# A change to a kernel

A Trainium2 kernel in raw Bass. Each change is traced through the code before it is run; then its result is given, and at the end why.

## The inputs

From the reference program:

~~~python
D_MODEL = 1024
BATCH = 1
SEQ = 1024
DEPTH = 1
HEAD_DIM = 64
Q_BLOCK = 128
NSA_HEADS = 8
NSA_KV = 1
NSA_GROUP = NSA_HEADS // NSA_KV
CMP_STRIDE = 16
CMP_LEN = 2 * CMP_STRIDE
CMP_HID = 256
SEL_BLOCK = 64
SEL_TOPK = 8
NSA_WINDOW = 512
SB_HEADS = 4
SWA_HEADS = 4
SWA_KV = 2
SWA_GROUP = SWA_HEADS // SWA_KV
SWA_WINDOW = 128
N_EXPERTS = 16
N_GROUPS = 4
EXPERTS_PER_GROUP = N_EXPERTS // N_GROUPS
TOP_K = 2
D_EXPERT = D_MODEL // 2
MOE_BLOCK = 512
N_BRANCH = 3
EPS = 1e-6
NEG = -1e30
BIG = 1e30
A_WIDTH = NSA_HEADS * HEAD_DIM
B_WIDTH = SB_HEADS * HEAD_DIM
C_WIDTH = SWA_HEADS * HEAD_DIM
IN_WIDTHS = (A_WIDTH, 6 * NSA_KV * HEAD_DIM, 3 * NSA_HEADS, 3 * B_WIDTH, C_WIDTH, 2 * SWA_KV * HEAD_DIM, N_BRANCH * D_MODEL)
N_IN = sum(IN_WIDTHS)
kernel_name = "hybrid_nsa_stickbreak_swa_moe"
f32 = jnp.float32
_drawn_inputs = setup_inputs
def setup_inputs(seed: int = 0) -> dict:
    key = jax.random.key(seed)
    ks = jax.random.split(key, 27)
    nrm = lambda k, shape, s: jax.random.normal(k, shape, f32) * s
    L, D, HD = DEPTH, D_MODEL, HEAD_DIM
    return {
        "x": nrm(ks[0], (BATCH, SEQ, D), 1.0),
        "c": nrm(ks[1], (BATCH, D), 1.0),
        "w_ada": nrm(ks[2], (L, D, 6 * D), 0.5 * D ** -0.5),
        "b_ada": nrm(ks[3], (L, 6 * D), 0.02),
        "g_norm_mix": 1.0 + nrm(ks[4], (L, D), 0.02),
        "g_norm_moe": 1.0 + nrm(ks[5], (L, D), 0.02),
        "w_in": nrm(ks[6], (L, D, N_IN), D ** -0.5),
        "cmp_pe_k": nrm(ks[7], (L, CMP_LEN, HD), 0.02),
        "cmp_w1_k": nrm(ks[8], (L, CMP_LEN * HD, CMP_HID), (CMP_LEN * HD) ** -0.5),
        "cmp_w2_k": nrm(ks[9], (L, CMP_HID, HD), CMP_HID ** -0.5),
        "cmp_pe_v": nrm(ks[10], (L, CMP_LEN, HD), 0.02),
        "cmp_w1_v": nrm(ks[11], (L, CMP_LEN * HD, CMP_HID), (CMP_LEN * HD) ** -0.5),
        "cmp_w2_v": nrm(ks[12], (L, CMP_HID, HD), CMP_HID ** -0.5),
        "nsa_q_gain": 1.0 + nrm(ks[13], (L, HD), 0.02),
        "nsa_k_gain": 1.0 + nrm(ks[14], (L, 3, HD), 0.02),
        "swa_q_gain": 1.0 + nrm(ks[15], (L, HD), 0.02),
        "swa_k_gain": 1.0 + nrm(ks[16], (L, HD), 0.02),
        "swa_sinks": nrm(ks[17], (L, SWA_HEADS), 1.0),
        "w_branch_a": nrm(ks[18], (L, A_WIDTH, D), A_WIDTH ** -0.5),
        "w_branch_b": nrm(ks[19], (L, B_WIDTH, D), B_WIDTH ** -0.5),
        "w_branch_c": nrm(ks[20], (L, C_WIDTH, D), C_WIDTH ** -0.5),
        "w_out": nrm(ks[21], (L, D, D), D ** -0.5),
        "w_router": nrm(ks[22], (D, N_EXPERTS), D ** -0.5),
        "router_bias": nrm(ks[23], (N_EXPERTS,), 0.01),
        "w_exp_gate": nrm(ks[24], (L, N_EXPERTS, D, D_EXPERT), D ** -0.5),
        "w_exp_up": nrm(ks[25], (L, N_EXPERTS, D, D_EXPERT), D ** -0.5),
        "w_exp_down": nrm(ks[26], (L, N_EXPERTS, D_EXPERT, D), D_EXPERT ** -0.5),
    }
def setup_inputs(seed=0):
    import zlib
    import numpy as np
    out = dict(_drawn_inputs(seed))
    spreads = {}
    factors = {'g_norm_mix': 6.001,
     'g_norm_moe': 2.734,
     'cmp_pe_k': 8.0,
     'cmp_w2_k': 2.855,
     'cmp_pe_v': 8.0,
     'nsa_q_gain': 8.0,
     'nsa_k_gain': 8.0,
     'swa_q_gain': 6.429,
     'swa_k_gain': 6.577,
     'swa_sinks': 187.451}
    for name, (base, spread) in spreads.items():
        noise = np.random.default_rng([zlib.crc32(name.encode()), seed]).standard_normal(out[name].shape)
        drawn = base * np.exp(spread * noise) if base else spread * noise
        out[name] = __import__('jax').numpy.asarray(drawn.astype(out[name].dtype))
    for name, factor in factors.items():
        out[name] = (out[name] * factor).astype(out[name].dtype)
    return out
~~~

## The kernel

This version passes the check below. Parts that the changes do not touch are left out, as marked.

~~~python
from contextlib import ExitStack
import numpy as np
import concourse.bass as bass
from concourse import mybir
ALU = mybir.AluOpType
ACT = mybir.ActivationFunctionType
AX = mybir.AxisListType
F32 = mybir.dt.float32
F32R = mybir.dt.float32r
BF16 = mybir.dt.bfloat16
I32 = mybir.dt.int32
U32 = mybir.dt.uint32
P = 128
BANK = 512
HD = 64
EPS = 1e-6
MASKED = -1e30
NSA_H, SB_H, SWA_H = 8, 4, 4
CMP_STRIDE, CMP_LEN, CMP_HID = 16, 32, 256
SEL_BLOCK, SEL_TOPK, NSA_WINDOW = 64, 8, 512
N_GROUPS = 4
ROW_POS, ROW_SEL, AUG = 64, 96, 112
GELU_C = 1.5957691216057308
FORCE, TAKEN, TAKEN_MIN = 1e30, 3e30, 2.5e30
SLOT = 4096
# ... lines 26 to 32 left out
        self.eng, self.sem, self.n = eng, sem, 0
# ... lines 34 to 38 left out
def hybrid_trunk(nc, x, c, w_ada, b_ada, g_norm_mix, g_norm_moe, w_in, cmp_pe_k, cmp_w1_k, cmp_w2_k, cmp_pe_v,
                 cmp_w1_v, cmp_w2_v, nsa_q_gain, nsa_k_gain, swa_q_gain, swa_k_gain, swa_sinks, w_branch_a,
                 w_branch_b, w_branch_c, w_out, w_router, router_bias, w_exp_gate, w_exp_up, w_exp_down, out):
    _, T, D = x.shape
    NT, NK = T // P, D // P
    NE, DE = w_exp_gate.shape[1], w_exp_gate.shape[3]
    A_W, B_W, C_W = NSA_H * HD, SB_H * HD, SWA_H * HD
    NC = T // CMP_STRIDE - 1
# ... lines 47 to 54 left out
    x2d = x.rearrange("b t d -> (b t) d")
    out2d = out.rearrange("b t d -> (b t) d")
# ... lines 57 to 59 left out
    with ctx:
        def sb(name, shape, dt=F32):
            return ctx.enter_context(nc.sbuf_tensor(name, shape, dt))
# ... lines 63 to 66 left out
        def sem(name):
            return ctx.enter_context(nc.semaphore(name))
        arena = [twice(f"arena{i}", [P, 2 * SLOT]) for i in range(3)]
        def part_of(i, a=0, b=SLOT, r=0):
            return arena[i // 2][r][:, i % 2 * SLOT + a:i % 2 * SLOT + b]
# ... lines 72 to 84 left out
        bc, bc_r = twice("bc", [P, 8 * T])
        qbT, kbT, qcT, kcT = (bc[:, 2 * T * i:2 * T * (i + 1)].rearrange("p (g t) -> p g t", g=2) for i in range(4))
        ga_bc, gm_bc = sb("ga_bc", [P, D]), sb("gm_bc", [P, D])
# ... lines 88 to 90 left out
        swa_bias = sb("swa_bias", [P, SWA_H, 2 * P])
# ... lines 92 to 104 left out
        psum = ctx.enter_context(nc.psum_tensor("psum", [P, 8, BANK], F32))
# ... lines 106 to 224 left out
        before = None
# ... lines 226 to 251 left out
                s["T"].append(slots[tile0]["cmp"])
# ... lines 253 to 331 left out
        GATE_BANK = psum[:, 3, :]
        gate_w = [part_of(0, i * NK * P, (i + 1) * NK * P).rearrange("p (k n) -> p k n", k=NK) for i in range(3)]
        z_stage = [part_of(0, 3 * NK * P + i * BANK, 3 * NK * P + (i + 1) * BANK) for i in range(2)]
        gate_in, branch_in = [sem(f"gate_in{i}") for i in range(3)], [sem(f"branch_in{i}") for i in range(2)]
        g_full, z_ok = sem("g_full"), sem("z_ok")
        z_out, z_in = [sem("z_out0"), sem("z_out1")], [sem("z_in0"), sem("z_in1")]
# ... lines 338 to 340 left out
        def branch_w(m):
            a = m % 4 * NK * P
            return part_of(4 + m // 4, a, a + NK * P).rearrange("p (k n) -> p k n", k=NK)
        def z_group(m):
            return part_of(2 + m % 2, 0, 6 * BANK)
        oT = heads[:, :].rearrange("p (n k t) -> p n k t", n=NT, k=NK)
        yT = bc[:, :].rearrange("p (k t) -> p k t", k=NK)
        x1 = heads[:, :].rearrange("p (n d) -> p n d", n=NT)
        gated = kv[:, 2 * BANK:3 * BANK]
        xr = [kv[:, (2 + i) * D:(3 + i) * D] for i in range(2)]
# ... lines 351 to 361 stand in the diff
            "out_full", "x1_ok", "x1_sq", "x1_rstd", "xn2_ok", "xn2_out", "xn2T_full", "h2T_act", "h2T_dve", "rt_full"))
        wr_in = sem("wr_in")
        mod_rows, mod_rows_act, x1_out = sem("mod_rows"), sem("mod_rows_act"), sem("x1_out")
        a2_bc, b2_bc = kv[:, 0:D], kv[:, D:2 * D]
        route = [kv[:, i * P:(i + 1) * P] for i in range(12)]
        r3 = [r.rearrange("p (n e) -> p n e", n=NT) for r in route]
        iota_e, iota_m = sb("iota_e", [P, NE]), sb("iota_m", [P, NT])
        chosen = sb("chosen", [P, P], BF16)
        ones_b, before_b = sb("ones_b", [P, P], BF16), sb("before_b", [P, P], BF16)
# ... lines 371 to 385 stand in the diff
        def w_raw(e, i):
            return part_of(3 * (e % 2) + i)
# ... lines 388 to 404 stand in the diff
        @block.sync
        def _(sp):
            def load(i):
# ... lines 408 to 417 left out
            for n in range(2):
                sp.dma_start(xt[n], x2d[n * P:(n + 1) * P, :]).then_inc(x_in[n], 16)
            for i in ORDER[0:5]:
                load(i)
            for n in range(2, NT):
                sp.dma_start(xt[n], x2d[n * P:(n + 1) * P, :]).then_inc(x_in[n], 16)
# ... lines 424 to 435 left out
            sp.dma_start(rbias[:, :], router_bias.partition_broadcast(P)).then_inc(wr_in, 16)
            for g in range(N_GATE):
                sp.wait_ge(z_ok, g + 1)
# ... lines 439 to 446 stand in the diff
                                 ).then_inc(branch_in[m // 4], 16)
            for i in range(2):
# ... lines 449 to 452 left out
            sp.wait_ge(t_full, n_g)
            sp.wait_ge(pv_done, n_v)
# ... lines 455 to 460 stand in the diff
            def load_expert(e, i):
                w = (wge, wue, wde)[i]
                sp.dma_start(as_k(w_raw(e, i), i), w[e]).then_inc(expert_w[3 * (e % 2) + i], 16)
            sp.wait_ge(mix_done, 3 * 2 * NK)
            for i in range(3):
                load_expert(1, i)
            load_expert(0, 2)
# ... lines 468 to 481 stand in the diff
            sp.wait_ge(dest_ok, 1)
            for e in range(2, NE):
                b_next = sp.value_load(plan_i[0:1, NE + e - 1:NE + e], min_val=1, max_val=N_BLK - 1)
                for i, read in enumerate((gate_full, up_full, y_full)):
# ... lines 486 to 500 stand in the diff
            one(pool.memset(ident[:, :], 0.0))
            one(pool.affine_select(out=ident[:, :], in_=ident[:, :], compare_op=ALU.not_equal, fill=1.0, base=0,
                                   pattern=[[-1, P]], channel_multiplier=1))
            one(pool.tensor_copy(identb[:, :], ident[:, :]))
            one(pool.memset(gain[ROW_POS:ROW_SEL, 0:1], 8.0))
            one(pool.memset(ones_f[:, :], 1.0))
# ... lines 507 to 513 left out
            pool.dma_start(ga_bc[:, :], b_ada[0, 2 * D:3 * D].partition_broadcast(P)).then_inc(gain_in, 16)
            pool.dma_start(gm_bias, b_ada[0, 5 * D:6 * D].partition_broadcast(P)).then_inc(gain_in, 16)
# ... lines 516 to 539 left out
            for t, base, step, mult in ((tri_causal, 0, -1, 1), (tri_low, -1, 1, -1), (tri_strict, -1, -1, 1)):
                one(pool.memset(t[:, :], 0.0))
                one(pool.affine_select(out=t[:, :], in_=t[:, :], compare_op=ALU.is_ge, fill=MASKED, base=base,
                                       pattern=[[step, P]], channel_multiplier=mult))
            one(pool.memset(stair[:, :], 0.0))
            one(pool.affine_select(out=stair[:, :], in_=stair[:, :], compare_op=ALU.is_ge, fill=MASKED,
                                   base=16 * 56 - (CMP_LEN - 1), pattern=[[-CMP_STRIDE, 120]], channel_multiplier=1))
            one(pool.iota(swa_bias[:, 0, :], pattern=[[-1, 2 * P]], base=P, channel_multiplier=1,
                          allow_small_or_imprecise_dtypes=True))
# ... lines 549 to 555 left out
            for k in (kwinT, kslcT):
                pos = k[ROW_POS:ROW_SEL, :]
                one(pool.iota(pos, pattern=[[1, T]], base=0, channel_multiplier=0, allow_small_or_imprecise_dtypes=True))
                one(pool.affine_select(out=pos, in_=pos, compare_op=ALU.is_equal, fill=0.0, base=0,
                                       pattern=[[0, T]], channel_multiplier=1))
            blocks = kslcT[ROW_SEL:AUG, :]
            one(pool.memset(blocks, 1.0))
            one(pool.affine_select(out=blocks, in_=blocks, compare_op=ALU.is_ge, fill=0.0, base=0,
                                   pattern=[[1, T]], channel_multiplier=-SEL_BLOCK))
            one(pool.affine_select(out=blocks, in_=blocks, compare_op=ALU.is_ge, fill=0.0, base=SEL_BLOCK - 1,
                                   pattern=[[-1, T]], channel_multiplier=SEL_BLOCK))
            cend = kcmpT[ROW_POS:ROW_SEL, :]
            one(pool.iota(cend, pattern=[[CMP_STRIDE, NC + 1]], base=CMP_LEN - 1, channel_multiplier=0,
                          allow_small_or_imprecise_dtypes=True))
            one(pool.affine_select(out=cend, in_=cend, compare_op=ALU.is_equal, fill=0.0, base=0,
                                   pattern=[[0, NC + 1]], channel_multiplier=1))
            one(pool.iota(force[:, :, :], pattern=[[-2, NT], [1, NSEL]], base=0, channel_multiplier=0,
                          allow_small_or_imprecise_dtypes=True))
            pool.iota(stp[:, 30:31], pattern=[[0, 1]], base=0, channel_multiplier=1,
                      allow_small_or_imprecise_dtypes=True).then_inc(tables, 1)
# ... lines 576 to 581 left out
            for m, r in enumerate(rides):
# ... lines 583 to 585 left out
                    pool.wait_ge(sb_arg, m)
                pool.tensor_scalar(zl[:, 0:w], zs[:, 0:w], 40.0, 0.0, ALU.subtract, ALU.max).then_inc(sb_sp, 1)
            one(pool.iota(iota_e[:, :], pattern=[[1, NE]], base=0, channel_multiplier=0,
# ... lines 589 to 632 stand in the diff
            act.wait_ge(rowsT, 1)
            act.wait_ge(cond_ok, 1)
            act.activation(cond[:, :], cols[:, 0:NK], ACT.Exp, scale=-1.0).then_inc(cond_e, 1)
# ... lines 636 to 709 left out
            for q, s in enumerate(slots):
                u = s["unit"]
                if u:
# ... lines 713 to 717 left out
                    col = {"win": 0, "slc": NSA_H, "swa": 2 * NSA_H}[k] + u["h"]
# ... lines 719 to 722 left out
                    act.activation(prob[q % 2][:, 0:w], src, ACT.Exp, bias=negm[:, q % 4:q % 4 + 1],
                                   accum_out=den[:, u["n"] % 2, col:col + 1]).then_inc(p_ok, 1)
# ... lines 725 to 741 left out
                if r:
# ... lines 743 to 745 left out
                    act.activation(zs[:, 0:w], score_buf(r)[:, 0:w], ACT.Copy).then_inc(sb_z, 1)
                g, ks = gate_steps(q)
                if NK - 1 in ks:
# ... lines 749 to 751 left out
                    act.activation(z_stage[g % 2], GATE_BANK, ACT.Copy).then_inc(z_ok, 1)
# ... lines 753 to 755 left out
            act.wait_ge(mix_done, 3 * 2 * NK)
            act.wait_ge(y_ok, 4 * NK)
            act.wait_ge(mod_rows, 1)
            act.activation(a2_bc.rearrange("p (a d) -> p a d", a=2), psum[:, 4:6, :], ACT.Copy).then_inc(mod_rows_act, 1)
            for n in range(NT + 1):
                if n < NT:
# ... lines 762 to 764 left out
                    act.activation(xr[n % 2], x1[:, n, :], ACT.Square, accum_out=st[:, SSX:SSX + 1]).then_inc(x1_sq, 1)
                if n:
                    act.wait_ge(xn2T_full, n)
                    act.activation(h2T[:, 4:8, :], psum[:, 5, :].rearrange("p (k t) -> p k t", k=4),
                                   ACT.Copy).then_inc(h2T_act, 1)
            act.wait_ge(rt_full, NT)
            act.activation(route[0], psum[:, 6, 0:P], ACT.Sigmoid).then_inc(score_ok, 1)
            def expert_weights_hi(e, b_e):
                for i, read in enumerate((gate_full, up_full, y_full)):
# ... lines 774 to 776 left out
                    for c in range(2):
                        cs = slice(c * SLOT // 2, (c + 1) * SLOT // 2)
                        act.activation(ew_hi[i][:, cs], w_raw(e, i)[:, cs], ACT.Copy).then_inc(w_hi_ok, 1)
            def expert_tokens_hi():
                for h in range(2):
# ... lines 782 to 801 stand in the diff
                if e:
                    expert_weights_hi(e, b_e)
                with act.Fori(b_e, b_next) as j:
                    expert_out_act(j)
                    act.wait_ge(gate_full, j + 2)
                    act.activation(silu_g, psum[:, 0, :], ACT.Silu).then_inc(silu_ok, 1)
                    act.wait_ge(aT_full, j * 2 + 1)
                    act.activation(aT_hi[:, 0:2, :], psum[:, 4, 0:2 * P].rearrange("p (k t) -> p k t", k=2),
                                   ACT.Copy).then_inc(aT_hi_ok, 1)
                    act.wait_ge(aT_full, j * 2 + 2)
                    act.activation(aT_hi[:, 2:4, :], psum[:, 7, 0:2 * P].rearrange("p (k t) -> p k t", k=2),
                                   ACT.Copy).then_inc(aT_hi_ok, 1)
# ... lines 814 to 822 stand in the diff
            dve.wait_ge(rowsT, 1)
            own(dve.tensor_copy(peT[:, :], psum[:, 7, P:P + CMP_LEN]))
            dve.tensor_copy(cols[:, :], psum[:, 7, 0:9 * NK]).then_inc(cond_ok, 1)
# ... lines 826 to 1115 left out
            for n in range(NT + 1):
                if n < NT:
                    dve.wait_ge(out_full, n + 1)
                    dve.wait_ge(xr_in[n % 2], 16 * (n // 2 + 1))
                    if n:
                        dve.wait_ge(xn2_ok, n)
# ... lines 1122 to 1124 left out
                    dve.tensor_tensor(x1[:, n, :], x1[:, n, :], xr[n % 2], ALU.add).then_inc(x1_ok, 1)
# ... lines 1126 to 1128 left out
                if n < NT:
# ... lines 1130 to 1135 left out
                    dve.tensor_tensor(xn2, xn2, b2_bc, ALU.add).then_inc(xn2_ok, 1)
            score, val, t_a, oh1, oh2, t_b = r3[0], r3[1], r3[2], r3[3], r3[4], r3[5]
            dve.wait_ge(routing_tables, 1)
            dve.wait_ge(wr_in, 32)
            dve.wait_ge(score_ok, 1)
# ... lines 1141 to 1155 left out
            def first_best(dst, src, tmp_, mx, w):
# ... lines 1157 to 1161 left out
                own(dve.tensor_tensor(dst, tmp_, b3(mx, w), ALU.is_equal))
            first_best(g3[4], g3[0], g3[1], red[0], N_GROUPS)
            own(dve.tensor_scalar(g_[4], g_[4], -MASKED, MASKED, ALU.mult, ALU.add))
            own(dve.tensor_tensor(v4, v4, g_[4].unsqueeze(2).to_broadcast([P, NG8, NE // N_GROUPS]), ALU.add))
            first_best(oh1, val, t_a, red[0], NE)
            own(dve.scalar_tensor_tensor(val, oh1, 2 * MASKED, val, ALU.mult, ALU.add))
            first_best(oh2, val, t_a, red[0], NE)
# ... lines 1169 to 1175 stand in the diff
            for n in range(1, NT):
                own(dve.tensor_tensor(run[:, n, :], run[:, n - 1, :], tot[:, n - 1, :], ALU.add))
            cnt = route[8][:, 64:64 + NE]
            own(dve.tensor_tensor(cnt, run[:, NT - 1, :], tot[:, NT - 1, :], ALU.add))
            t8 = route[2].rearrange("p (e m) -> p e m", e=NE)
            own(dve.tensor_tensor(t8, cnt.unsqueeze(2).to_broadcast([P, NE, NT]),
                                  iota_m[:, :].unsqueeze(1).to_broadcast([P, NE, NT]), ALU.is_gt))
            nb, base, last = plan_f[:, 0:NE], plan_f[:, NE:2 * NE], plan_f[:, 2 * NE:2 * NE + 1]
# ... lines 1184 to 1189 left out
            own(dve.tensor_copy(last, ends[:, NE - 1:NE]))
            own(dve.tensor_scalar(plan_f[:, 2 * NE + 1:2 * NE + 2], last, -1.0, float(N_BLK), ALU.mult, ALU.add))
            own(dve.tensor_copy(plan_i[:, :], plan_f[:, :]))
            own(dve.tensor_tensor(pos, pos, run, ALU.add))
            own(dve.scalar_tensor_tensor(pos, base.unsqueeze(1).to_broadcast([P, NT, NE]), float(P), pos,
                                         ALU.mult, ALU.add))
            for j, oh in enumerate((oh1, oh2)):
# ... lines 1197 to 1202 stand in the diff
            own(dve.tensor_tensor(red[1], w12[:, 0, :], w12[:, 1, :], ALU.add))
# ... lines 1204 to 1209 stand in the diff
                    dve.wait_ge(w_hi_ok, 6 * e + c + 1)
                    dve.tensor_tensor(ew_lo(e, i)[:, cs], w_raw(e, i)[:, cs], ew_hi[i][:, cs].bitcast(F32),
                                      ALU.subtract).then_inc(w_lo_ok, 1)
            def expert_tokens_lo(j):
                for h in range(2):
                    dve.wait_ge(xs_hi_ok, j * 2 + h + 1)
# ... lines 1216 to 1229 stand in the diff
                b_e, b_next = b_next, dve.value_load(plan_i[0:1, NE + e + 1:NE + e + 2], min_val=1, max_val=N_BLK - 1)
# ... lines 1231 to 1237 stand in the diff
                        cs = slice(c * 2 * P, (c + 1) * 2 * P)
                        dve.tensor_tensor(act_a[:, cs], silu_g[:, cs], psum[:, 1, cs], ALU.mult).then_inc(a_ok, 1)
                    for c in range(2):
                        dve.wait_ge(aT_hi_ok, j * 2 + c + 1)
                        ins = dve.tensor_tensor(aT_lo[:, 2 * c:2 * c + 2, :],
                                                psum[:, (4, 7)[c], 0:2 * P].rearrange("p (k t) -> p k t", k=2),
# ... lines 1244 to 1258 stand in the diff
                c = r % 4 * 4
                pe.wait_ge(ada_ok, r + 1)
                for j in range(4):
# ... lines 1262 to 1308 left out
            for s in range(4 * NT + 1):
                ch, n = divmod(s, NT)
                if s < 4 * NT:
# ... lines 1312 to 1320 left out
                    for k in range(NK):
                        mm = pe.matmul(psum[:, 4 + s % 3, 0:w], hT[:, k, n * P:(n + 1) * P],
# ... lines 1323 to 1473 left out
            def gate_matmuls(q):
                g, ks = gate_steps(q)
                t, hf = divmod(g, 2)
                for k in ks:
# ... lines 1478 to 1482 left out
                    mm = pe.matmul(GATE_BANK, gate_w[t % 3][:, k, :], hT[:, k, hf * BANK:(hf + 1) * BANK],
                                   start=(k == 0), stop=(k == NK - 1))
                    if k == NK - 1:
                        mm.then_inc(g_full, 1)
# ... lines 1487 to 1508 left out
            for r in range(3 * 2 * NK):
# ... lines 1510 to 1512 left out
                if r >= 4:
                    pe.wait_ge(mix_done, r - 3)
                k0, k1 = ((0, 4), (4, 6), (6, 8))[b]
                for k in range(k0, k1):
                    mm = pe.matmul(psum[:, 2 * (r % 4) + 1, :], branch_w(m)[:, k, :],
                                   oT[:, hf * 4:(hf + 1) * 4, k, :], start=(k == k0), stop=(k == k1 - 1))
                mm.then_inc(mix_full, 1)
            def router(n):
                for k in range(NK):
                    mm = pe.matmul(psum[:, 6, n * NE:(n + 1) * NE], h2T[:, k, :], wr[:, k, :],
                                   start=(k == 0), stop=(k == NK - 1))
                mm.then_inc(rt_full, 1)
            pe.wait_ge(y_ok, 4 * NK)
            for i, m in enumerate((mod_a2, mod_b2)):
                for k in range(NK):
                    mm = pe.matmul(psum[:, 4 + 2 * i + k // 4, (k % 4) * P:(k % 4 + 1) * P], m[:, k:k + 1].to_broadcast([P, P]),
                                   ident[:, :], start=True, stop=True)
            mm.then_inc(mod_rows, 1)
# ... lines 1531 to 1533 left out
            for n in range(NT + 2):
                if n < NT:
                    if n >= 2:
                        pe.wait_ge(x1_ok, n - 1)
                    for h in range(2):
                        for k in range(NK):
                            mm = pe.matmul(psum[:, 2 * (n % 2) + h, :], yT[:, k, n * P:(n + 1) * P],
# ... lines 1541 to 1551 stand in the diff
                    ins.then_inc(xn2T_full, 1)
            pe.wait_ge(h2T_act, NT)
            pe.wait_ge(h2T_dve, NT)
            router(NT - 1)
            pe.wait_ge(routing_tables, 1)
# ... lines 1557 to 1562 stand in the diff
                                       ident[:, :])
                ins.then_inc(full, 1)
            def project_tokens(i, e, w_hi, w_lo, full):
# ... lines 1566 to 1571 left out
                for k in range(NK):
                    if k % 4 == 0:
                        pe.wait_ge(w_lo_ok, c0 + k // 4 + 1)
                    mm = pe.matmul(out, xs_hi[:, k, :], w_lo[:, k, :], start=False, stop=(k == NK - 1))
                mm.then_inc(full, 1)
            pe.nop().then_inc(xsT_full, 1)
            pe.nop().then_inc(gate_full, 1)
            pe.nop().then_inc(up_full, 1)
            pe.nop().then_inc(y_full, 1)
            pe.wait_ge(xs_in, 16)
# ... lines 1582 to 1584 left out
            for e in range(NE):
                b_e, b_next = b_next, pe.value_load(plan_i[0:1, NE + e + 1:NE + e + 2], min_val=1, max_val=N_BLK - 1)
                hi, lo = [as_k(ew_hi[i], i) for i in range(3)], [as_k(ew_lo(e, i), i) for i in range(3)]
                with pe.Fori(b_e, b_next) as j:
                    pe.wait_ge(xs_lo_ok, j + 1)
                    pe.wait_ge(a_ok, j * 2 + 1)
                    project_tokens(0, e, hi[0], lo[0], gate_full)
                    project_tokens(1, e, hi[1], lo[1], up_full)
                    pe.wait_ge(xs_in, j * 16 + 32)
                    expert_tokens(0, xsT_half)
                    for c in range(2):
                        pe.wait_ge(a_ok, j * 2 + 2 + c)
                        for k in range(2):
                            ins = pe.transpose(psum[:, (4, 7)[c], k * P:(k + 1) * P],
# ... lines 1599 to 1606 stand in the diff
                            pe.wait_ge(aT_hi_ok, j * 2 + k // 2 + 1)
                        for h in range(2):
                            hs = slice(h * BANK, (h + 1) * BANK)
                            pe.matmul(psum[:, 5 + h, :], aT_hi[:, k, :], lo[2][:, k, hs], start=(k == 0), stop=False)
                            pe.matmul(psum[:, 5 + h, :], aT_hi[:, k, :], hi[2][:, k, hs], start=False, stop=False)
                    pe.wait_ge(aT_lo_ok, j + 1)
                    for k in range(4):
                        for h in range(2):
                            mm = pe.matmul(psum[:, 5 + h, :], aT_lo[:, k, :], hi[2][:, k, h * BANK:(h + 1) * BANK],
                                           start=False, stop=(k == 3))
                    mm.then_inc(y_full, 1)
def kernel(**inputs):
    import concourse.bacc as bacc
    from concourse.bass_utils import run_bass_kernel_spmd
    nc = bacc.Bacc("TRN2", target_bir_lowering=False, num_devices=1)
    arrays, args = {}, []
    for name in NAMES:
# ... lines 1624 to 1629 stand in the diff
~~~

## The check

Each version is built for the chip and then run in the instruction-level simulator with its race detector on. The run must end, and the outputs must be finite and agree with the reference within bounds. A version can fail by a data race, a semaphore race, a deadlock, NaN or inf, wrong values, a read of memory that it has not written, or a refusal by the build. The simulator fills memory that was never written with NaN and refuses most reads of bytes that still belong to an earlier tile.

## Change 1, to the kernel above

~~~diff
--- before.py
+++ after.py
@@ -351,11 +351,8 @@
         xn2, h2T = kv[:, 4 * D:5 * D], kv[:, 5 * D:6 * D].rearrange("p (k t) -> p k t", k=NK)
         wr, rbias = sb("wr", [P, NK, NE]), sb("rbias", [P, NE])
         N_BLK = 2 * T // P + NE
-        xn_dram = nc.dram_tensor("xn_dram", [T, D], F32, kind="Internal").ap()
-        x1_dram = nc.dram_tensor("x1_dram", [T, D], F32, kind="Internal").ap()
+        xn_dram = nc.dram_tensor("xn_dram", [T + P, D], F32, kind="Internal").ap()
         z_dram = nc.dram_tensor("z_dram", [NK, P, 6 * BANK], F32, kind="Internal").ap()
-        y_dram = nc.dram_tensor("y_dram", [(N_BLK + 1) * P, D], F32, kind="Internal").ap()
-        slot_tok = nc.dram_tensor("slot_tok", [(N_BLK + 2) * P, 1], U32, kind="Internal").ap()
         mix_full, sig_ok, mix_done, y_ok = (sem(s) for s in ("mix_full", "sig_ok", "mix_done", "y_ok"))
         xr_in = [sem("xr_in0"), sem("xr_in1")]
         out_full, x1_ok, x1_sq, x1_rstd, xn2_ok, xn2_out, xn2T_full, h2T_act, h2T_dve, rt_full = (sem(s) for s in (
@@ -371,15 +368,22 @@
         w12, dest_f = sb("w12", [P, 2, NT]), sb("dest_f", [P, 2, NT])
         dest = sb("dest", [P, 2, NT], U32)
         plan_f, plan_i = sb("plan_f", [P, 2 * NE + 2]), sb("plan_i", [P, 2 * NE + 2], I32)
-        tok_id, zero_u = sb("tok_id", [P, NT], U32), sb("zero_u", [P, N_BLK + 2], U32)
-        score_ok, chosen_ok, rank_full, dest_ok, table_zero, table_ok, routing_tables = (sem(s) for s in (
-            "score_ok", "chosen_ok", "rank_full", "dest_ok", "table_zero", "table_ok", "routing_tables"))
+        slot_idx, slot_w = sb("slot_idx", [P, N_BLK + 2], U32), sb("slot_w", [P, N_BLK + 2])
+        in_idx, out_idx, w_cur = sb("in_idx", [P, 1], U32), sb("out_idx", [P, 1], U32), sb("w_cur", [P, 1])
+        pb_u, pb_f = sb("pb_u", [P, 2, 2 * NT], U32), sb("pb_f", [P, 2, 2 * NT])
+        tok_less, spare_row = sb("tok_less", [P, 2 * NT]), sb("spare_row", [P, 1])
+        iota_p, iota_b = swa_bias[:, 0, 0:P], swa_bias[:, 1, 0:N_BLK]
+        hot_p = bc[:, 6 * D:8 * D].rearrange("p (a s) -> p a s", a=2 * NT)
+        hot_b, hot_t = (bc[:, 4 * D + i * BANK:4 * D + (i + 1) * BANK].rearrange("p (a b) -> p a b", a=2 * NT) for i in range(2))
+        score_ok, chosen_ok, rank_full, dest_ok, routing_tables = (sem(s) for s in (
+            "score_ok", "chosen_ok", "rank_full", "dest_ok", "routing_tables"))
+        hot_ok, hot_w_ok, slot_full, slot_w_full, slot_ok, slot_w_ok = (sem(s) for s in (
+            "hot_ok", "hot_w_ok", "slot_full", "slot_w_full", "slot_ok", "slot_w_ok"))
         xs = kv[:, 2 * D:3 * D]
         xs_hi, xs_lo = (kv_r[:, i * D:(i + 1) * D].rearrange("p (k t) -> p k t", k=NK) for i in (3, 4))
         aT_hi, aT_lo = (kv_r[:, 5 * D + i * BANK:5 * D + (i + 1) * BANK].rearrange("p (k t) -> p k t", k=4) for i in range(2))
         silu_g, act_a = bc[:, 4 * D:4 * D + BANK], bc[:, 4 * D + BANK:5 * D]
         y_sb = bc[:, 5 * D:6 * D]
-        idx = sb("idx", [P, 1], U32)
         ew_hi = [heads_r[:, 0:SLOT], heads_r[:, SLOT:2 * SLOT], bc_r[:, 0:SLOT]]
         def ew_lo(e, i):
             return part_of(3 * (e % 2) + i, r=1)
@@ -388,17 +392,14 @@
         def as_k(w, i):
             return w.rearrange("p (k n) -> p k n", k=(NK, NK, 4)[i])
         expert_w = [sem(f"expert_w{i}") for i in range(6)]
-        idx_in, xs_in, xsT_half, xsT_full, xs_hi_ok, xs_lo_ok = (sem(s) for s in (
-            "idx_in", "xs_in", "xsT_half", "xsT_full", "xs_hi_ok", "xs_lo_ok"))
+        xs_in, xsT_half, xsT_full, xs_hi_ok, xs_lo_ok = (sem(s) for s in (
+            "xs_in", "xsT_half", "xsT_full", "xs_hi_ok", "xs_lo_ok"))
         w_hi_ok, w_lo_ok = sem("w_hi_ok"), sem("w_lo_ok")
-        gate_full, up_full, silu_ok, a_ok, aT_full, aT_hi_ok, aT_lo_ok, y_full, y_act, y_dve, y_out = (
-            sem(s) for s in ("gate_full", "up_full", "silu_ok", "a_ok", "aT_full", "aT_hi_ok", "aT_lo_ok", "y_full", "y_act",
-                             "y_dve", "y_out"))
+        gate_full, up_full, silu_ok, a_ok, aT_full, aT_hi_ok, aT_lo_ok, y_full, y_scaled, y_gated, y_out = (
+            sem(s) for s in ("gate_full", "up_full", "silu_ok", "a_ok", "aT_full", "aT_hi_ok", "aT_lo_ok", "y_full", "y_scaled",
+                             "y_gated", "y_out"))
+        in_idx_ok, w_cur_ok, y_zero = sem("in_idx_ok"), sem("w_cur_ok"), sem("y_zero")
         wge, wue, wde = (w.rearrange("l e (k p) n -> (l e) p k n", p=P) for w in (w_exp_gate, w_exp_up, w_exp_down))
-        pair = [[part_of((2 * n + j) // 4, (2 * n + j) % 4 * D, ((2 * n + j) % 4 + 1) * D) for j in range(2)] for n in range(NT)]
-        res = [part_of(4 + n // 4, n % 4 * D, (n % 4 + 1) * D) for n in range(NT)]
-        pair_in, res_in = [sem(f"pair_in{n}") for n in range(NT)], [sem(f"res_in{i}") for i in range(4)]
-        scaled, comb_ok, out_st = sem("scaled"), sem("comb_ok"), sem("out_st")
         spare_out = sem("spare_out")
         pool_go, sp_go = sem("pool_go"), sem("sp_go")
         block = ctx.enter_context(nc.Block())
@@ -439,8 +440,9 @@
                 sp.dma_start(z_dram[g // 6, :, g % 6 * BANK:(g % 6 + 1) * BANK], z_stage[g % 2]).then_inc(z_out[g % 2], 16)
                 if g % 2 and g // 2 + 3 < N_GATE // 2:
                     load_gate(g // 2 + 3)
-                if g <= N_BLK:
-                    sp.dma_start(y_dram[g * P:(g + 1) * P, :], x2d[0:P, :]).then_inc(spare_out, 16)
+                if g == 0:
+                    sp.dma_start(xn_dram[T:T + P, :], x2d[0:P, :]).then_inc(spare_out, 16)
+                    sp.dma_start(out2d[T:T + P, :], x2d[0:P, :]).then_inc(spare_out, 16)
             for m in range(NK):
                 for w, k0, k1 in ((w_branch_a, 0, 4), (w_branch_b, 4, 6), (w_branch_c, 6, 8)):
                     sp.dma_start(branch_w(m)[:, k0:k1, :], w.rearrange("l (k p) n -> p (l k) n", p=P)[:, :, m * P:(m + 1) * P]
@@ -455,6 +457,8 @@
             load_z(0)
             load_z(1)
             load(L_OUT + 1)
+            for n in range(2):
+                sp.dma_start(xr[n], x2d[n * P:(n + 1) * P, :]).then_inc(xr_in[n], 16)
             for m in range(2, NK):
                 sp.wait_ge(mix_done, 6 * (m - 1))
                 load_z(m)
@@ -468,14 +472,14 @@
             for n in range(NT):
                 if n >= 2:
                     sp.wait_ge(xn2_ok, n - 1)
-                sp.dma_start(xr[n % 2], x2d[n * P:(n + 1) * P, :]).then_inc(xr_in[n % 2], 16)
+                    sp.dma_start(xr[n % 2], x2d[n * P:(n + 1) * P, :]).then_inc(xr_in[n % 2], 16)
                 if n:
                     sp.wait_ge(xn2_ok, n)
                     sp.dma_start(xn_dram[(n - 1) * P:n * P, :], xn2).then_inc(xn2_out, 16)
-                    sp.dma_start(x1_dram[(n - 1) * P:n * P, :], x1[:, n - 1, :]).then_inc(x1_out, 16)
+                    sp.dma_start(out2d[(n - 1) * P:n * P, :], x1[:, n - 1, :]).then_inc(x1_out, 16)
             sp.wait_ge(xn2_ok, NT)
             sp.dma_start(xn_dram[(NT - 1) * P:NT * P, :], xn2).then_inc(xn2_out, 16)
-            sp.dma_start(x1_dram[(NT - 1) * P:NT * P, :], x1[:, NT - 1, :]).then_inc(x1_out, 16)
+            sp.dma_start(out2d[(NT - 1) * P:NT * P, :], x1[:, NT - 1, :]).then_inc(x1_out, 16)
             wait_used(sp, L_OUT + 1)
             load_expert(0, 0)
             load_expert(0, 1)
@@ -486,15 +490,6 @@
                     sp.wait_ge(read, b_next + 1)
                     sp.nop().then_inc(sp_go, 1)
                     load_expert(e, i)
-            n_blk = sp.value_load(plan_i[0:1, 2 * NE:2 * NE + 1], min_val=NE, max_val=N_BLK - 1)
-            sp.wait_ge(y_full, n_blk + 1)
-            sp.nop().then_inc(sp_go, 1)
-            for n in range(NT):
-                sp.dma_start(res[n], x1_dram[n * P:(n + 1) * P, :]).then_inc(res_in[n // 2], 16)
-            for n in range(NT):
-                sp.wait_ge(comb_ok, n + 1)
-                sp.dma_start(out2d[n * P:(n + 1) * P, :], res[n]).then_inc(out_st, 16)
-            sp.wait_ge(out_st, 16 * NT)
         @block.gpsimd
         def _(pool):
             one = Chain(pool, pool_own)
@@ -589,44 +584,59 @@
                           allow_small_or_imprecise_dtypes=True))
             one(pool.iota(iota_m[:, :], pattern=[[P, NT]], base=0, channel_multiplier=0,
                           allow_small_or_imprecise_dtypes=True))
-            one(pool.iota(tok_id[:, :], pattern=[[P, NT]], base=0, channel_multiplier=1))
-            one(pool.memset(zero_u[:, :], 0))
+            one(pool.iota(slot_idx[:, :], pattern=[[0, N_BLK + 2]], base=T, channel_multiplier=1))
+            one(pool.memset(slot_w[:, :], 0.0))
+            one(pool.iota(tok_less[:, :].rearrange("p (j n) -> p j n", j=2), pattern=[[0, 2], [P, NT]], base=-T,
+                          channel_multiplier=1, allow_small_or_imprecise_dtypes=True))
+            one(pool.iota(spare_row[:, :], pattern=[[0, 1]], base=T, channel_multiplier=1,
+                          allow_small_or_imprecise_dtypes=True))
+            pool.wait_ge(mix_done, 1)
+            one(pool.iota(iota_p, pattern=[[1, P]], base=0, channel_multiplier=0, allow_small_or_imprecise_dtypes=True))
+            one(pool.iota(iota_b, pattern=[[1, N_BLK]], base=0, channel_multiplier=0, allow_small_or_imprecise_dtypes=True))
             one(pool.memset(ones_b[:, :], 1.0))
             one(pool.memset(before_b[:, :], 1.0))
             pool.affine_select(out=before_b[:, :], in_=before_b[:, :], compare_op=ALU.is_gt, fill=0.0, base=0,
                                pattern=[[1, P]], channel_multiplier=-1).then_inc(routing_tables, 1)
-            pool.dma_start(slot_tok.rearrange("(p j) o -> p (j o)", p=P), zero_u[:, :]).then_inc(table_zero, 16)
             for n in range(NT):
                 pool.wait_ge(x1_sq, n + 1)
                 one(pool.tensor_scalar(stp[:, 0:1], st[:, SSX:SSX + 1], 1.0 / D, EPS, ALU.mult, ALU.add))
                 pool.tensor_tensor(stp[:, 1:2], stp[:, 0:1], half[:, 0:1], ALU.pow).then_inc(x1_rstd, 1)
-            pool.wait_ge(table_zero, 16)
-            pool.wait_ge(dest_ok, 1)
-            for n in range(NT):
-                for j in range(2):
-                    pool.indirect_dma_start(slot_tok, bass.IndirectOffsetOnAxis(ap=dest[:, j, n:n + 1], axis=0),
-                                            tok_id[:, n:n + 1], None).then_inc(table_ok, 16)
-            pool.wait_ge(table_ok, 16 * 2 * NT)
+            pool.wait_ge(out_full, NT)
+            pool.memset(y_sb, 0.0).then_inc(y_zero, 1)
+            pool.wait_ge(y_zero, 1)
             pool.wait_ge(xn2_out, 16 * NT)
+            pool.wait_ge(x1_out, 16 * NT)
+            pool.wait_ge(spare_out, 32)
+            def gather(col):
+                pool.tensor_copy(in_idx[:, :], slot_idx[:, col]).then_inc(in_idx_ok, 1)
+            pool.wait_ge(slot_ok, 1)
+            gather(slice(2, 3))
+            pool.wait_ge(in_idx_ok, 1)
+            pool.indirect_dma_start(xs, None, xn_dram, bass.IndirectOffsetOnAxis(ap=in_idx[:, 0:1], axis=0)).then_inc(xs_in, 16)
             n_blk = pool.value_load(plan_i[0:1, 2 * NE:2 * NE + 1], min_val=NE, max_val=N_BLK - 1)
-            def load_list(j):
-                pool.dma_start(idx[:, :], slot_tok[bass.ds(j * P + P, P), :] if not isinstance(j, int) else slot_tok[P:2 * P, :]).then_inc(idx_in, 16)
-            load_list(0)
-            with pool.Fori(0, n_blk + 1) as j:
-                pool.wait_ge(idx_in, j * 16 + 16)
-                pool.wait_ge(xsT_full, j + 1)
+            def add_rows(j):
+                pool.wait_ge(y_scaled, j + 1)
+                pool.tensor_tensor(y_sb, y_sb, gm_bc[:, :], ALU.mult).then_inc(y_gated, 1)
+                pool.tensor_copy(out_idx[:, :], slot_idx[:, bass.ds(j, 1)]).then_inc(y_gated, 1)
+                pool.wait_ge(y_gated, j * 2 + 2)
                 pool.nop().then_inc(pool_go, 1)
-                pool.indirect_dma_start(xs, None, xn_dram, bass.IndirectOffsetOnAxis(ap=idx[:, 0:1], axis=0)
+                pool.indirect_dma_start(out2d, bass.IndirectOffsetOnAxis(ap=out_idx[:, 0:1], axis=0), y_sb, None,
+                                        compute_op=ALU.add).then_inc(y_out, 16)
+            with pool.Fori(0, n_blk) as j:
+                add_rows(j)
+                pool.wait_ge(xs_in, j * 16 + 16)
+                pool.wait_ge(xsT_full, j + 2)
+                gather(bass.ds(j + 3, 1))
+                pool.wait_ge(in_idx_ok, j + 2)
+                pool.nop().then_inc(pool_go, 1)
+                pool.indirect_dma_start(xs, None, xn_dram, bass.IndirectOffsetOnAxis(ap=in_idx[:, 0:1], axis=0)
                                         ).then_inc(xs_in, 16)
-                pool.wait_ge(xs_in, j * 16 + 16)
-                load_list(j + 1)
+                pool.wait_ge(y_out, j * 16 + 16)
+            add_rows(n_blk)
+            pool.wait_ge(y_out, n_blk * 16 + 16)
+            add_rows(n_blk + 1)
             pool.wait_ge(y_out, n_blk * 16 + 32)
             pool.nop().then_inc(pool_go, 1)
-            for n in range(NT):
-                for j in range(2):
-                    pool.indirect_dma_start(pair[n][j], None, y_dram,
-                                            bass.IndirectOffsetOnAxis(ap=dest[:, j, n:n + 1], axis=0)
-                                            ).then_inc(pair_in[n], 16)
         @block.scalar
         def _(act):
             own = Chain(act, act_own)
@@ -782,20 +792,20 @@
                     act.activation(xs_hi[:, 4 * h:4 * h + 4, :], psum[:, 2 + h, :].rearrange("p (k t) -> p k t", k=4),
                                    ACT.Copy).then_inc(xs_hi_ok, 1)
             def expert_out_act(j):
+                act.activation(w_cur[:, :], slot_w[:, bass.ds(j + 1, 1)], ACT.Copy).then_inc(w_cur_ok, 1)
+                act.wait_ge(w_cur_ok, j + 1)
                 act.wait_ge(y_full, j + 1)
                 act.wait_ge(y_out, j * 16 + 16)
-                act.activation(y_sb[:, BANK:D], psum[:, 6, :], ACT.Copy).then_inc(y_act, 1)
-                act.wait_ge(y_act, j + 1)
-                act.wait_ge(y_dve, j + 1)
-                act.dma_start(y_dram[bass.ds(j * P, P), :], y_sb).then_inc(y_out, 16)
+                act.activation(y_sb.rearrange("p (a d) -> p a d", a=2), psum[:, 5:7, :], ACT.Copy, scale=w_cur[:, 0:1]
+                               ).then_inc(y_scaled, 1)
             act.wait_ge(x1_out, 16 * NT)
             expert_weights_hi(0, None)
             act.wait_ge(xsT_full, 2)
             expert_tokens_hi()
             act.wait_ge(dest_ok, 1)
             n_blk = act.value_load(plan_i[0:1, 2 * NE:2 * NE + 1], min_val=NE, max_val=N_BLK - 1)
-            act.wait_ge(spare_out, 16 * (N_BLK + 1))
-            act.nop().then_inc(y_out, 16)
+            act.wait_ge(slot_w_ok, 1)
+            act.nop().then_inc(y_scaled, 1)
             b_next = 0
             for e in range(NE):
                 b_e, b_next = b_next, act.value_load(plan_i[0:1, NE + e + 1:NE + e + 2], min_val=1, max_val=N_BLK - 1)
@@ -814,9 +824,6 @@
                     act.wait_ge(xsT_full, j + 3)
                     expert_tokens_hi()
             expert_out_act(n_blk)
-            for n in range(NT):
-                act.wait_ge(pair_in[n], 32)
-                act.activation(pair[n][0], pair[n][0], ACT.Copy, scale=w12[:, 0, n:n + 1]).then_inc(scaled, 1)
         @block.vector
         def _(dve):
             own = Chain(dve, dve_own)
@@ -1169,7 +1176,7 @@
             dve.tensor_tensor(chosen[:, :].rearrange("p (n e) -> p n e", n=NT), oh1, oh2, ALU.add).then_inc(chosen_ok, 1)
             dve.wait_ge(rank_full, 1)
             pos, tot = r3[9], r3[10]
-            own(dve.tensor_scalar(route[9], psum[:, 7, 0:P], float(P), None, ALU.add))
+            own(dve.tensor_copy(route[9], psum[:, 7, 0:P]))
             own(dve.tensor_copy(route[10], psum[:, 7, P:2 * P]))
             run = r3[11]
             own(dve.memset(run[:, 0, :], 0.0))
@@ -1197,6 +1204,19 @@
                 own(dve.tensor_tensor(t_a, pos, oh, ALU.mult))
                 own(dve.tensor_reduce(dest_f[:, j, :], t_a, AX.X, ALU.add))
             dve.tensor_copy(dest[:, :, :], dest_f[:, :, :]).then_inc(dest_ok, 1)
+            dve.wait_ge(dest_ok, 1)
+            dest16 = dest[:, :, :].rearrange("p j n -> p (j n)")
+            own(dve.tensor_scalar(pb_u[:, 0, :], dest16, P - 1, None, ALU.bitwise_and))
+            own(dve.tensor_scalar(pb_u[:, 1, :], dest16, 7, None, ALU.logical_shift_right))
+            own(dve.tensor_copy(pb_f[:, :, :], pb_u[:, :, :]))
+            own(dve.tensor_tensor(hot_b, iota_b.unsqueeze(1).to_broadcast([P, 2 * NT, N_BLK]),
+                                  pb_f[:, 1, :].unsqueeze(2).to_broadcast([P, 2 * NT, N_BLK]), ALU.is_equal))
+            own(dve.tensor_tensor(tok_less[:, :], tok_less[:, :], pb_f[:, 0, :], ALU.subtract))
+            own(dve.tensor_tensor(hot_t, hot_b, tok_less[:, :].unsqueeze(2).to_broadcast([P, 2 * NT, N_BLK]), ALU.mult))
+            for i in range(2):
+                js = slice(i * NT, (i + 1) * NT)
+                dve.tensor_tensor(hot_p[:, js, :], iota_p.unsqueeze(1).to_broadcast([P, NT, P]),
+                                  pb_f[:, 0, js].unsqueeze(2).to_broadcast([P, NT, P]), ALU.is_equal).then_inc(hot_ok, 1)
             for j, oh in enumerate((oh1, oh2)):
                 own(dve.tensor_tensor(t_a, score, oh, ALU.mult))
                 own(dve.tensor_reduce(w12[:, j, :], t_a, AX.X, ALU.add))
@@ -1204,6 +1224,12 @@
             own(dve.reciprocal(red[1], red[1]))
             for j in range(2):
                 own(dve.tensor_tensor(w12[:, j, :], w12[:, j, :], red[1], ALU.mult))
+            dve.tensor_tensor(hot_b, hot_b, w12[:, :, :].rearrange("p j n -> p (j n)").unsqueeze(2).to_broadcast([P, 2 * NT, N_BLK]),
+                              ALU.mult).then_inc(hot_w_ok, 1)
+            dve.wait_ge(slot_full, 1)
+            dve.tensor_scalar(slot_idx[:, 2:N_BLK + 2], psum[:, 6, 0:N_BLK], spare_row[:, 0:1], None, ALU.add).then_inc(slot_ok, 1)
+            dve.wait_ge(slot_w_full, 1)
+            dve.tensor_copy(slot_w[:, 2:N_BLK + 2], psum[:, 4, 0:N_BLK]).then_inc(slot_w_ok, 1)
             def expert_weights_lo(e):
                 for c in range(6):
                     i, cs = c // 2, slice(c % 2 * SLOT // 2, (c % 2 + 1) * SLOT // 2)
@@ -1216,14 +1242,9 @@
                     ins = dve.tensor_tensor(xs_lo[:, 4 * h:4 * h + 4, :], psum[:, 2 + h, :].rearrange("p (k t) -> p k t", k=4),
                                             xs_hi[:, 4 * h:4 * h + 4, :].bitcast(F32), ALU.subtract)
                 ins.then_inc(xs_lo_ok, 1)
-            def expert_out_dve(j):
-                dve.wait_ge(y_full, j + 1)
-                dve.wait_ge(y_out, j * 16 + 16)
-                dve.tensor_copy(y_sb[:, 0:BANK], psum[:, 5, :]).then_inc(y_dve, 1)
             expert_weights_lo(0)
             expert_tokens_lo(0)
             dve.wait_ge(dest_ok, 1)
-            n_blk = dve.value_load(plan_i[0:1, 2 * NE:2 * NE + 1], min_val=NE, max_val=N_BLK - 1)
             dve.nop().then_inc(a_ok, 1)
             b_next = 0
             for e in range(NE):
@@ -1231,7 +1252,6 @@
                 if e:
                     expert_weights_lo(e)
                 with dve.Fori(b_e, b_next) as j:
-                    expert_out_dve(j)
                     dve.wait_ge(silu_ok, j + 1)
                     dve.wait_ge(up_full, j + 2)
                     for c in range(2):
@@ -1244,15 +1264,6 @@
                                                 aT_hi[:, 2 * c:2 * c + 2, :].bitcast(F32), ALU.subtract)
                     ins.then_inc(aT_lo_ok, 1)
                     expert_tokens_lo(j + 1)
-            expert_out_dve(n_blk)
-            for n in range(NT):
-                dve.wait_ge(pair_in[n], 32)
-                dve.wait_ge(scaled, n + 1)
-                dve.wait_ge(res_in[n // 2], 32)
-                y1, y2 = pair[n]
-                own(dve.scalar_tensor_tensor(y1, y2, w12[:, 1, n:n + 1], y1, ALU.mult, ALU.add))
-                own(dve.tensor_tensor(y1, y1, gm_bc[:, :], ALU.mult))
-                dve.tensor_tensor(res[n], res[n], y1, ALU.add).then_inc(comb_ok, 1)
         @block.tensor
         def _(pe):
             def ada_columns(r):
@@ -1541,11 +1552,11 @@
                                            slot(slot_of(L_OUT + h))[:, k, :], start=(k == 0), stop=(k == NK - 1))
                     mm.then_inc(out_full, 1)
                 if 1 <= n <= NT:
-                    pe.wait_ge(xn2_ok, n)
                     if n >= 2:
                         pe.wait_ge(h2T_act, n - 1)
                         pe.wait_ge(h2T_dve, n - 1)
                         router(n - 2)
+                    pe.wait_ge(xn2_ok, n)
                     for k in range(NK):
                         ins = pe.transpose(psum[:, 4 + k // 4, (k % 4) * P:(k % 4 + 1) * P], xn2[:, k * P:(k + 1) * P],
                                            ident[:, :])
@@ -1557,6 +1568,15 @@
             pe.wait_ge(chosen_ok, 1)
             pe.matmul(psum[:, 7, 0:P], before_b[:, :], chosen[:, :], start=True, stop=True)
             pe.matmul(psum[:, 7, P:2 * P], ones_b[:, :], chosen[:, :], start=True, stop=True).then_inc(rank_full, 1)
+            for a in range(2 * NT):
+                if a % NT == 0:
+                    pe.wait_ge(hot_ok, a // NT + 1)
+                mm = pe.matmul(psum[:, 6, 0:N_BLK], hot_p[:, a, :], hot_t[:, a, :], start=(a == 0), stop=(a == 2 * NT - 1))
+            mm.then_inc(slot_full, 1)
+            pe.wait_ge(hot_w_ok, 1)
+            for a in range(2 * NT):
+                mm = pe.matmul(psum[:, 4, 0:N_BLK], hot_p[:, a, :], hot_b[:, a, :], start=(a == 0), stop=(a == 2 * NT - 1))
+            mm.then_inc(slot_w_full, 1)
             def expert_tokens(half, full):
                 for k in range(4 * half, 4 * half + 4):
                     ins = pe.transpose(psum[:, 2 + half, (k % 4) * P:(k % 4 + 1) * P], xs[:, k * P:(k + 1) * P],
@@ -1599,8 +1619,7 @@
                                                act_a[:, (2 * c + k) * P:(2 * c + k + 1) * P], ident[:, :])
                         ins.then_inc(aT_full, 1)
                     expert_tokens(1, xsT_full)
-                    pe.wait_ge(y_act, j + 1)
-                    pe.wait_ge(y_dve, j + 1)
+                    pe.wait_ge(y_scaled, j + 2)
                     for k in range(4):
                         if k % 2 == 0:
                             pe.wait_ge(w_lo_ok, 6 * e + 5 + k // 2)
@@ -1624,6 +1643,7 @@
         a = np.ascontiguousarray(inputs[name])
         arrays[f"in_{name}_dram"] = a
         args.append(nc.dram_tensor(f"in_{name}_dram", a.shape, mybir.dt.from_np(a.dtype), kind="ExternalInput").ap())
-    args.append(nc.dram_tensor("out_0_dram", inputs["x"].shape, F32, kind="ExternalOutput").ap())
+    b, t, d = inputs["x"].shape
+    args.append(nc.dram_tensor("out_0_dram", (b, t + P, d), F32, kind="ExternalOutput").ap())
     hybrid_trunk(nc, *args)
-    return run_bass_kernel_spmd(nc, [arrays], core_ids=[0]).results[0]["out_0_dram"]
+    return np.ascontiguousarray(run_bass_kernel_spmd(nc, [arrays], core_ids=[0]).results[0]["out_0_dram"][:, :t])
~~~

### Trace

1. Hunks in order.
- `xn_dram` and `out` gain P spare rows; `x1_dram`, `y_dram`, `slot_tok`, `pair`, `res` and their semaphores go.
- New SBUF: `slot_idx`, `slot_w` [P,34], `in_idx`, `out_idx`, `w_cur`, `pb_u`, `pb_f`, `tok_less`, `spare_row`; views `iota_p`, `iota_b` in `swa_bias`; `hot_p` = bc[6D:8D], `hot_b` = bc[4D:4D+512], `hot_t` = bc[4D+512:5D].
- `y_act`, `y_dve` become `y_scaled`, `y_gated`; new `in_idx_ok`, `w_cur_ok`, `y_zero`, `hot_*`, `slot_*`.
- SP: two spare-row stores; `xr[0]`, `xr[1]` loads move before the `load_z(m)` loop; `x1` goes to `out2d`; the tail goes.
- Pool: new tables, `memset(y_sb)`, gather by `in_idx`, `add_rows` with an accumulating scatter.
- ACT: `expert_out_act` scales banks 5 and 6 into `y_sb`; primes `y_scaled`.
- DVE: `route[9]` loses +P; one-hot tables; reads of banks 6 and 4; `expert_out_dve` and the combine go.
- PE: `xn2_ok` wait moves after `router(n - 2)`; slot matmuls into banks 6 and 4; waits on `y_scaled`.

2. Shapes. T=1024, NT=8, N_BLK=32. `hot_b` is 512/16 = 32 wide, `hot_p` 2048/16 = 128 wide. `gather(bass.ds(j + 3, 1))` with j ≤ 30 reaches column 33 of 34; `slot_w[:, ds(j + 1)]` reaches 32. All in range.

3. Early `xr` loads. `xr[0]` = kv[2048:3072], `xr[1]` = kv[3072:4096]; `gated` = kv[1024:1536] is disjoint. The loads stand after `wait_ge(t_full, n_g)` and `wait_ge(pv_done, n_v)`. The attention layout of `kv` is left out, so whether a last reader remains cannot be decided. Counts: one load per semaphore early, then n=2..7 add three each; DVE waits 16·(n//2+1), up to 64. Matches.

4. `iota_p`, `iota_b` overwrite `swa_bias` after `pool.wait_ge(mix_done, 1)`. The mix consumes `oT`, the attention output, so the bias readers come earlier; the exact reader lines are left out. DVE reads them after `wait_ge(routing_tables, 1)`, which follows the chained iotas.

5. Slot values. Slot s = 128b+p gets sum of hot_p·hot_t = (tok − T − p); adding `spare_row` = T+p gives tok. An empty slot gives T+p, a spare row, distinct per partition. Integers below 2048 are exact in fp32. Within a block one expert holds each token once, so scatter indices are unique.

6. Block numbering. The old table kept block j at rows (j+1)P; now block b is column b+2. First gather is column 2 (block 0), trip j gathers column j+3 (block j+1). `add_rows(j)` scatters column j, block j−2. It waits `y_scaled ≥ j+1`: the primer gives 1, `expert_out_act(j')` gives j'+2, so j' = j−1, which waits `y_full ≥ j`, meaning block j−2, weight column j'+1 = j. Consistent. `add_rows(0)` adds zeros to spare rows; `add_rows(1)` has weight 0 on stale banks 5 and 6, which hold mod rows, transposes, router scores and slot values, all written and finite. `add_rows(n_blk+1)` needs n_blk+2; ACT supplies 1 + (n_blk+1). Met.

7. Deadlock? Pool trip j needs `y_scaled ≥ j+1`, from `expert_out_act(j−1)`, which waits `y_out ≥ 16j`; `add_rows(0..j−1)` supply it. PE trip j needs `xs_in ≥ 16j+32`, from Pool trip j, which needs ACT trip j−1's first call and `xsT_full ≥ j+2` (PE trip j−1, or the pre-loop transposes). ACT's `expert_weights_hi(e)` waits for block b_e−1 to finish; that PE trip needs `y_scaled ≥ b_e+1` from ACT trip b_e−1, already issued. No cycle.

8. `y_sb` and the index tiles. The scatter j reads `y_sb` and `out_idx`; ACT rewrites `y_sb` after `wait_ge(y_out, j*16+16)`, and Pool rewrites `out_idx` after the trip-end `wait_ge(y_out, ...)`. `in_idx` is rewritten after `wait_ge(xs_in, j*16+16)`. One DMA is in flight per semaphore. `y_gated` takes two increments, and the wait j·2+2 needs both. The scatters follow `x1_out ≥ 128` and `spare_out ≥ 32`, and each other through `y_out`. `memset(y_sb)` follows `out_full ≥ NT`, the last PE read of `yT`. `w_cur` rewrite at j+1 follows `y_out ≥ 16(j+1)+16`? No: the copy stands before that wait. It is a same-engine write after ACT's own read one trip earlier, with the `gate_full` and `aT_full` waits between; the risk is small.

9. DVE `hot_b`. `hot_t` reads it in an `own(...)` chained instruction; later `own` waits cover it before the in-place multiply. `hot_p` carries `hot_ok`, and the chain wait before it covers `hot_t`. PE's second group waits `hot_w_ok`. `silu_g` and `act_a` alias these bytes, written only after PE's `gate_full`, which follows both groups in matmul order.

10. Bank 6. Router scores were read by ACT before `score_ok`, which DVE waits on before `hot_ok`. DVE reads bank 6 after `slot_full`. ACT's first read of banks 5:7 follows `slot_w_ok`, incremented after DVE's bank 6 read completes? The two are consecutive DVE instructions in one FIFO, and additionally Pool waits `slot_ok` before its first scatter, whose `y_out ≥ 16` ACT needs. Closed.

11. Bank 4. PE writes after `hot_w_ok`; earlier readers of the `xn2` transposes are covered by `h2T_act`, `h2T_dve ≥ NT`. DVE reads after `slot_w_full`. The next PE write, the aT transposes, waits `a_ok ≥ 2`, a later DVE increment. While DVE reads bank 6 PE writes bank 4: different banks.

12. Banks 5 and 6 in the loop. PE's down matmuls of trip j wait `y_scaled ≥ j+2`, ACT's read of block j−1. That replaces both removed waits, since ACT is now the sole reader.

13. Moved `xn2_ok` wait. `router(n−2)` at step n reads `h2T` after `h2T_act`, `h2T_dve ≥ n−1`. The next `h2T` write waits `xn2T_full ≥ n`, issued by PE after the router. Bank 6 also held `mod_b2` rows: DVE's read of them precedes its `h2T_dve` increment if it sits before the loop; that line is left out.

14. Removed DVE waits. `expert_out_dve` waited `y_full` and `y_out`. `act_a` rewriting in trip j follows `up_full ≥ j+2`, later than PE's transposes of trip j−1. `aT_lo` rewriting follows `aT_hi_ok`, hence `aT_full`, after the down matmuls of j−1. `gm_bc` is read on Pool after `slot_ok`, late in DVE's stream. `ew_lo` for expert e follows `w_hi_ok`.

15. Legality. Pool operands are all SBUF; accumulate is issued from GpSimd, as the Trainium skill's "DMA: Bandwidth & Descriptors" requires. Bitwise ops are u32 to u32, cast separately. DVE writes u32 from PSUM fp32 into SBUF with one PSUM input. A two-bank ACT read already appears at `psum[:, 4:6, :]`, and the skill's errata page allows it.

16. Forecast. No certain fault was found. The riskiest new access is the accumulating scatter reading `y_sb` and updating `out2d`, closed by `pool.wait_ge(y_out, j * 16 + 16)` and ACT's matching wait. The early `xr` loads over `kv` remain undecided on printed lines. A pass is expected, with a data race as the next likeliest result.

Verdict before the run: it passes the check (chance of passing: 66 in 100).

### Result

The version passed the check. It also gave the right result on a Trainium2 chip.

## Why change 1 passed

A near version failed with a data race:

~~~text
PsumBankConflict: PSUM bank conflict (core 0): DVE READ(psum) and the earlier PE WRITE(psum) both use PSUM bank 6, partitions 0-31, and nothing orders them: the earlier instruction is PE instruction #3562 and engine DVE is only synchronized with PE instructions through #3553.
Prior Instruction I-12851 :  PE Matmult out=[dt.float32@psum_set+3104:[[4096, 128], [1, 32]]] in=[dt.float32@bc_set+4352:[[8192, 128], [1, 32]], dt.float32@bc_set+7168:[[8192, 128], [1, 128]]] start_tensor_calc=False stop_tensor_calc=False tile_size=(128, 128) tile_position=(0, 0) 
[cut]
~~~

From that version to this one:

~~~diff
--- before.py
+++ after.py
@@ -1230,5 +1230,5 @@
             dve.tensor_scalar(slot_idx[:, 2:N_BLK + 2], psum[:, 6, 0:N_BLK], spare_row[:, 0:1], None, ALU.add).then_inc(slot_ok, 1)
             dve.wait_ge(slot_w_full, 1)
-            dve.tensor_copy(slot_w[:, 2:N_BLK + 2], psum[:, 6, N_BLK:2 * N_BLK]).then_inc(slot_w_ok, 1)
+            dve.tensor_copy(slot_w[:, 2:N_BLK + 2], psum[:, 4, 0:N_BLK]).then_inc(slot_w_ok, 1)
             def expert_weights_lo(e):
                 for c in range(6):
@@ -1576,5 +1576,5 @@
             pe.wait_ge(hot_w_ok, 1)
             for a in range(2 * NT):
-                mm = pe.matmul(psum[:, 6, N_BLK:2 * N_BLK], hot_p[:, a, :], hot_b[:, a, :], start=(a == 0), stop=(a == 2 * NT - 1))
+                mm = pe.matmul(psum[:, 4, 0:N_BLK], hot_p[:, a, :], hot_b[:, a, :], start=(a == 0), stop=(a == 2 * NT - 1))
             mm.then_inc(slot_w_full, 1)
             def expert_tokens(half, full):
~~~

The most fragile new place is the pair of slot-table matmul groups on PE and their two DVE readers. `dve.wait_ge(slot_full, 1)` releases the read of `psum[:, 6, 0:N_BLK]` once the index group ends. PE then needs only `pe.wait_ge(hot_w_ok, 1)`, which DVE raises before that read, so the 16 matmuls of the weight group can run while DVE reads bank 6. The version holds because that group writes `psum[:, 4, 0:N_BLK]`, and DVE reads bank 4 only after `dve.wait_ge(slot_w_full, 1)`.

The near version put the weight group in `psum[:, 6, N_BLK:2 * N_BLK]`. The message's matmul writes at offset 3104 = 6·512 + 32, that column range, and reads bc at 4352 = 4·1024 + 8·32 and 7168 = 6·1024 + 8·128: `hot_b[:, 8, :]` and `hot_p[:, 8, :]`. DVE was synchronized only through #3553, nine instructions before #3562, which fits the matmul carrying `slot_full`. The DVE read is not printed; it is likely the `slot_idx` add.

The rule comes from the Trainium skill, "PSUM — Partial Sum Buffer", and the message agrees: two engines on one bank and quadrant at once collide even on disjoint columns, raising an error and giving readers wrong data. The near version on a chip: not run.

The trace in hindsight. Step 11 decided it: "While DVE reads bank 6 PE writes bank 4: different banks", the overlap on which the near version failed. Steps 3, 4 and 13 rested on left-out lines: the `kv` layout under the early `xr` loads, the `swa_bias` readers and the DVE read of the `mod_b2` rows. The race detector flagged none of them, which settles those doubts for the check. Step 8 closed the `w_cur` rewrite on a guess ("the risk is small"); it was not flagged either. Step 16 named the accumulating scatter as the riskiest access, while the near version's run points to the bank of the weight group.

To carry over. When a change adds two PE matmul groups in a row and another engine reads the first result after a semaphore raised between them, check that the second group writes a different PSUM bank or quadrant, or waits for that read; disjoint columns of one bank do not separate them.
